# A change to a kernel

A Trainium2 kernel in Tile. Each change is traced through the code before it is run; then its result is given, and at the end why.

## The inputs

From the reference program:

~~~python
D_MODEL = 2048
BATCH = 1
SEQ = 1024
DEPTH = 1
GRID_W = 64
PLE_DIM = 256
D_ATTN = 1024
N_HEADS = 8
N_KV_HEADS = 2
HEAD_DIM = D_ATTN // N_HEADS
ROPE_THETA = 10000.0
Q_BLOCK = 128
D_SSM = 1024
SSM_GROUP = 16
N_SSM_GROUPS = D_SSM // SSM_GROUP
SSM_STATE = 64
DT_MIN = 0.001
DT_MAX = 0.1
D_MIX = D_ATTN + D_SSM
D_KV = N_KV_HEADS * HEAD_DIM
IN_SPLITS = (D_ATTN, D_KV, D_KV, D_ATTN, D_SSM, D_SSM)
D_IN = sum(IN_SPLITS)
EPS = 1e-6
kernel_name = "hybrid_gqa_axialrope_bis5_block"
~~~

The reference program's inputs, by name, type and shape:

~~~text
x: float32 [1, 1024, 2048]
p: float32 [1, 1, 1024, 256]
norm_mix: float32 [1, 2048]
w_in: float32 [1, 2048, 4608]
q_norm: float32 [1, 128]
k_norm: float32 [1, 128]
ssm_a_re: float32 [1, 2, 64, 64]
ssm_a_im: float32 [1, 2, 64, 64]
ssm_log_dt: float32 [1, 2, 64]
ssm_b_re: float32 [1, 2, 64, 64, 16]
ssm_b_im: float32 [1, 2, 64, 64, 16]
ssm_c_re: float32 [1, 2, 64, 16, 64]
ssm_c_im: float32 [1, 2, 64, 16, 64]
ssm_d: float32 [1, 1024]
w_glu: float32 [1, 1024, 2048]
b_glu: float32 [1, 2048]
w_out: float32 [1, 2048, 2048]
norm_ple: float32 [1, 2048]
w_ple_gate: float32 [1, 2048, 2048]
w_ple_proj: float32 [1, 256, 2048]
norm_final: float32 [2048]
~~~

## The kernel

This version passes the check below. Parts that the changes do not touch are left out, as marked.

~~~python
import math
from contextlib import ExitStack
import concourse.bass as bass
import concourse.tile as tile
from concourse import mybir
from concourse.masks import make_identity
from concourse._compat import with_exitstack
F32 = mybir.dt.float32
F32R = mybir.dt.float32r
I32 = mybir.dt.int32
ALU = mybir.AluOpType
AF = mybir.ActivationFunctionType
AX = mybir.AxisListType
SEQ = 1024
# ... lines 15 to 42 left out
def ssm_params(nc, pool, are, aim, ldt, sgn, prm_a, prm_b):
# ... lines 44 to 50 left out
    def tt(a, b, op, out=None, eng=nc.vector):
        out = new() if out is None else out
        ops.append(lambda: eng.tensor_tensor(g(out), g(a), g(b), op))
# ... lines 54 to 56 left out
    def ts(a, s1, op0, s2=None, op1=None, out=None):
        out = new() if out is None else out
        if s2 is None:
            ops.append(lambda: nc.vector.tensor_scalar(g(out), g(a), s1, None, op0))
        else:
            ops.append(lambda: nc.vector.tensor_scalar(g(out), g(a), s1, s2, op0, op1))
        return out
    def stt(a, s, b, op0, op1, out=None):
        out = new() if out is None else out
        ops.append(lambda: nc.vector.scalar_tensor_tensor(g(out), g(a), s, g(b), op0, op1))
# ... lines 67 to 74 left out
    def pow2(n):
        t = ts(n, 127.0, ALU.add, 8388608.0, ALU.mult)
        i = new(I32)
        ops.append(lambda: nc.vector.tensor_copy(g(i), g(t)))
# ... lines 79 to 98 left out
    def copy(out, a, eng=nc.vector):
        ops.append(lambda: eng.tensor_copy(g(out), g(a)))
    def power(re, im, k, rot):
        pl = nc.gpsimd
        n = 1 << k
        if k == 0:
            ops.append(lambda: pl.memset(prm_a[:, :, re], 1.0))
            ops.append(lambda: pl.memset(prm_a[:, :, im], 0.0))
# ... lines 107 to 113 left out
        by = [Lazy(lambda i=i: g(rot[:, i])[:, :, None].to_broadcast(sh)) for i in range(2)]
# ... lines 115 to 132 left out
    half = ts(k, 0.5, ALU.mult)
    d = tt(half, rnd(half), ALU.subtract)
# ... lines 135 to 144 left out
    for _ in range(3):
# ... lines 146 to 160 left out
    ops.append(lambda: pl.tensor_scalar(prm_a[:, :, P_G : P_G + 8], prm_a[:, :, P_G + 16 : P_G + 24], -1.0, None, ALU.mult))
# ... lines 162 to 167 left out
    ops.append(lambda: nc.vector.reciprocal(g(rden), g(den)))
# ... lines 169 to 174 left out
    ops.append("table a")
    e0 = pair()
    ops.append(lambda: nc.vector.memset(g(e0[:, 0]), 1.0))
    ops.append(lambda: nc.vector.memset(g(e0[:, 1]), 0.0))
# ... lines 179 to 190 left out
    for a, b in ((P_E + 16, P_E), (P_W, P_W + 16), (P_W + 8, P_W + 8)):
        ops.append(lambda a=a, b=b: nc.vector.tensor_scalar(
            prm_b.get()[:, :, b : b + 8], prm_b.get()[:, :, a : a + 8], -1.0, None, ALU.mult))
    ops.append("table b")
    return ops
class Kernel:
# ... lines 197 to 203 left out
    W_DMA, W_SPLIT = 4, 2
    SSM_PERIOD = 13
    def __init__(self, ctx, tc, ins, out):
        self.tc, self.nc, self.ctx = tc, tc.nc, ctx
        self.i, self.out = ins, out
        def pool(name, **kw):
            return ctx.enter_context(tc.tile_pool(name=name, **kw))
        self.const = pool("const", bufs=1)
        self.big = pool("big", bufs=self.NBIG)
        self.wp = pool("wp", bufs=4)
        self.sm = pool("sm", bufs=1)
        self.ps = pool("ps", bufs=1, space=bass.MemoryType.PSUM)
# ... lines 216 to 218 left out
    def bg(self, gen):
        self.bgs.append(gen)
    def tick(self):
        self.nt += 1
        for g in list(self.bgs):
            try:
                next(g)
            except StopIteration:
                self.bgs.remove(g)
        if self.fq and self.fq[0][0] <= self.nt and (not self.paced or self.nt % 5 != 4):
            self.fill(*self.fq.pop(0)[1:])
# ... lines 230 to 241 left out
        return self.ps.tile([128, SEQ], F32, name=name, tag="A", bufs=2)
    def psC(self, name, shape=(128, 512)):
        return self.ps.tile(list(shape), F32, name=name, tag="C", bufs=4)
    @staticmethod
    def half(h):
        return slice(512 * h, 512 * h + 512)
    def split(self, H, L, src, scale=None):
        nc = self.nc
        if scale is None:
            nc.scalar.copy(H, src)
            nc.vector.tensor_tensor(L, src, H.bitcast(F32), ALU.subtract)
        else:
            nc.scalar.activation(H, src, AF.Copy, scale=scale)
            nc.vector.scalar_tensor_tensor(L, src, scale, H.bitcast(F32), ALU.mult, ALU.subtract)
    def split_pool(self, H, L, src):
        nc = self.nc
        nc.gpsimd.tensor_copy(H, src)
        nc.gpsimd.tensor_tensor(L, src, H.bitcast(F32), ALU.subtract)
# ... lines 260 to 291 left out
    def w_plan(self):
        q = []
        def tile_(w, nk):
            q.extend((w[:, 128 * j : 128 * min(j + 4, nk)], min(4, nk - j)) for j in range(0, nk, 4))
        w_in = self.i["w_in"]
        first = self.order[:2]
        for j in range(4):
            for kind, n in first:
                q.append((w_in[self.COL[kind] + n, :, self.half(j)], 4))
        for kind, n in self.order[2:]:
            tile_(w_in[self.COL[kind] + n], KD)
        self.w_end = len(q)
        for _ in range(2):
# ... lines 305 to 310 left out
    def w_dma(self):
        src, k = self.wq[len(self.w_raw)]
        raw = self.wp.tile([128, 512], F32, name="wraw", tag="wraw", bufs=3)
        self.nc.sync.dma_start(raw[:, : k * 128], src)
        self.w_raw.append(raw)
    def w_split(self):
        n = len(self.w_hl)
        k = self.wq[n][1]
        H = self.wp.tile([128, 4, 128], F32R, name="wH", tag="wH", bufs=4)
        L = self.wp.tile([128, 4, 128], F32R, name="wL", tag="wL", bufs=4)
        self.split(H[:, :k], L[:, :k], self.w_raw[n].rearrange("p (k m) -> p k m", m=128)[:, :k])
        self.w_raw[n] = None
        self.w_hl.append((H, L))
    def w_next(self):
        n = self.wi
        while len(self.w_raw) < min(n + self.W_DMA + 1, self.w_end):
# ... lines 327 to 329 left out
        while len(self.w_hl) < min(n + self.W_SPLIT + 1, self.w_end):
# ... lines 331 to 335 left out
    def sw_plan(self):
# ... lines 337 to 342 left out
        ):
            for pr in pairs:
                self.su.append([w[n][:, 128 * k : 128 * k + 512] for n in pr for k in (k0, k0 + 4)])
        self.sr, self.shl, self.sg = {}, {}, 0
    def sw_dma(self, u, blocks):
        if u < len(self.su):
            for j in blocks:
                r = self.bk.tile([128, 512], F32, name="sraw", tag="sraw", bufs=6)
# ... lines 351 to 354 left out
            self.sr[o] = self.wp.tile([128, 512], F32, name="wraw", tag="wraw", bufs=3)
        eng = self.nc.vector if 18 <= u < 23 else self.nc.gpsimd
        eng.tensor_tensor(self.sr[o], self.sr[a], self.sr[b], op)
    def sw_prep(self, g):
# ... lines 359 to 363 left out
        H = self.wp.tile([128, 4, 128], F32R, name="wH", tag="wH", bufs=4)
        L = self.wp.tile([128, 4, 128], F32R, name="wL", tag="wL", bufs=4)
        raw = self.sr[src].rearrange("p (k m) -> p k m", m=128)
        hp = self.ps.tile([128, 4, 128], F32, name="hp", tag="A", bufs=2)
        self.nc.scalar.copy(H, raw)
        self.nc.scalar.copy(hp, H.bitcast(F32))
        self.nc.vector.tensor_tensor(L, raw, hp, ALU.subtract)
        self.shl[g] = (H, L)
# ... lines 372 to 374 left out
        elif i == 1:
            self.sw_sum(u, A11, A11, A21, ALU.subtract)
            del self.sr[A21]
        elif i == 2:
            self.sw_sum(u, A12, A12, S2, ALU.subtract)
            del self.sr[S2]
        elif i == 3:
            del self.sr[A11]
            self.sw_dma(u + 1, (0, 1))
        elif i == 4:
            del self.sr[S1]
        elif i == 5:
# ... lines 387 to 390 left out
    def sw_next(self):
# ... lines 392 to 396 left out
        return self.shl.pop(g)
    def consts(self):
# ... lines 399 to 409 left out
        self.ones = c.tile([128, 128], F32, name="ones")
        nc.gpsimd.memset(self.ones, 1.0)
        self.dT = c.tile([64, NG], F32, name="dT")
        self.rope_t = c.tile([128, 2, 64], F32, name="rope_t")
        self.Bm = []
        for j in range(2):
            t = c.tile([128, 2, 2, 48], F32, name=f"Bm{j}")
            nc.gpsimd.memset(t, 0.0)
            self.Bm.append(t)
        self.rq = c.tile([128, NH * T], F32, name="rq")
        self.rqs = c.tile([128, NH * T], F32, name="rqs")
        self.rk = c.tile([128, T], F32, name="rk")
        self.ev = c.tile([128, T], F32, name="ev")
        self.xsq = c.tile([128, SEQ], F32, name="xsq")
    def scratch(self):
        def d(name, shape=(128, SEQ)):
            return self.dr.tile(list(shape), F32, name=name)
        self.d_u = [d(f"d_u{n}", (T, 128, C)) for n in range(8)]
        self.d_y = [d(f"d_y{n}", (T, 128, C)) for n in range(8)]
        self.d_ga = [d(f"d_ga{n}") for n in range(8)]
        self.d_gs = [d(f"d_gs{n}") for n in range(8)]
        self.d_q = [d(f"d_q{n}") for n in range(NH)]
        self.d_k = [d(f"d_k{n}") for n in range(NKV)]
        self.d_v = [d(f"d_v{n}") for n in range(NKV)]
        self.d_o = [d(f"d_o{n}") for n in range(NH)]
        self.d_y2 = [d(f"d_y2_{n}") for n in range(8)]
        self.d_ms = [d(f"d_ms{n}") for n in range(8)]
        self.d_p = [d(f"d_p{n}") for n in range(KD)]
        self.d_h = [d(f"d_h{n}") for n in range(KD)]
        self.d_t = [[d(f"d_t{s}_{k}", (2, 128, SEQ)) for k in range(4)] for s in range(4)]
        self.d_g = [d(f"d_g{n}") for n in range(KD)]
        self.d_pa = d("d_pa", (128, NG, NPA))
        self.d_pb = d("d_pb", (128, NG, NPB))
    def x_dma(self, k):
        if k >= KD:
            return
        xt = self.xp.tile([128, SEQ], F32, name="xraw", tag="xraw", bufs=5)
        for s in [self.half(0), self.half(1)] if k == 0 else [slice(0, SEQ)]:
            self.nc.sync.dma_start(xt[:, s], self.i["xT"][k][:, s])
        self.xraw.append(xt)
    def x_split(self, k):
        H = self.b4(f"hH{k}", dt=F32R)
        L = self.b4(f"hL{k}", dt=F32R)
        self.hH.append(H)
        self.hL.append(L)
        for s in [self.half(0), self.half(1)] if k == 0 else [slice(0, SEQ)]:
            self.split(H[:, s], L[:, s], self.xraw[k][:, s], self.g_mix[:, k : k + 1])
    def x_sq(self, k):
        nc = self.nc
        xt = self.xraw[k]
        self.xraw[k] = None
        if k == 0:
            nc.scalar.activation(self.xsq, xt, AF.Square)
            return
        sq = self.xp.tile([128, SEQ], F32, name="xq", tag="xq", bufs=2)
        nc.scalar.activation(sq, xt, AF.Square)
        nc.vector.tensor_tensor(self.xsq, self.xsq, sq, ALU.add)
    def x_rstd(self):
        self.rstd = self.xsq
        pc = self.colsum([self.xsq[:, self.half(h)] for h in range(2)])
        yield
        self.rsqrt(pc, DM, self.rk)
        self.nc.vector.tensor_scalar(self.ev, pc, EPS / DM, EPS * EPS, ALU.mult, ALU.add)
        dg = [self.spread(self.rk[:, 4 * h : 4 * h + 4]) for h in range(2)]
        for _ in range(4):
            yield
        for h in range(2):
            r = self.rows(dg[h])
            self.nc.vector.tensor_copy(self.xsq[:, self.half(h)], r)
        yield
    def mm_k(self, ps, w, kk, k):
        nc = self.nc
        H, L = w
        rH, rL = self.hH[k], self.hL[k]
        for h in range(2):
            s = self.half(h)
            nc.tensor.matmul(ps[h], H[:, kk, :], rH[:, s], start=(k == 0), stop=False)
            nc.tensor.matmul(ps[h], H[:, kk, :], rL[:, s], start=False, stop=False)
        for h in range(2):
            nc.tensor.matmul(ps[h], L[:, kk, :], rH[:, self.half(h)], start=False, stop=(k == KD - 1))
# ... lines 490 to 502 stand in the diff
        self.nc.vector.tensor_tensor(z, ps[h], self.rstd[:, self.half(h)], ALU.mult)
        return z, self.half(h)
    def fin_u(self, j, ps):
        for h in range(2):
            z, s = self.evac(ps, h)
            yield
            self.nc.sync.dma_start(
                self.d_u[j][4 * h : 4 * h + 4].rearrange("t f c -> f t c"), z.rearrange("p (t c) -> p t c", t=4)
            )
    def fin_gate(self, dst, ps):
        for h in range(2):
            z, s = self.evac(ps, h)
            self.nc.scalar.activation(z, z, AF.Silu)
            yield
            yield
            self.nc.sync.dma_start(dst[:, s], z)
    def fin_ga(self, j, ps):
        return self.fin_gate(self.d_ga[j], ps)
    def fin_gs(self, j, ps):
        return self.fin_gate(self.d_gs[j], ps)
    def fin_v(self, j, ps):
        nc = self.nc
        zs = [self.evac(ps, h) for h in range(2)]
        for _ in range(8):
            yield
        os_ = []
        for z, s in zs:
            pc = self.psC("vtr")
            for b in range(4):
                nc.tensor.transpose(pc[:, 128 * b : 128 * b + 128], z[:, 128 * b : 128 * b + 128], self.ident)
            o = self.t2k("tq")
            nc.scalar.copy(o, pc)
            os_.append((o, s))
            yield
        for o, s in os_:
            yield
            nc.sync.dma_start(self.d_v[j][:, s], o)
    def rope_ap(self, which, p, h):
        n = p.stop - p.start
        if p.start < 64:
            return self.rope_t[p, which, 0:16][:, None, :, None].to_broadcast((n, 4, 16, 8))
        a = self.rope_t[p, which, 32 * h : 32 * h + 32].rearrange("p (t j) -> p t j", t=4)
        return a[:, :, None, :].to_broadcast((n, 4, 16, 8))
    def rope(self, z, dst):
        nc = self.nc
        def v4(a):
            return a.rearrange("p (t b j) -> p t b j", t=4, j=8)
        t2 = self.t2k("t4", (128, SEQ))
        for a in range(4):
            b = a ^ 1
            nc.sync.dma_start(t2[32 * b : 32 * b + 32], z[32 * a : 32 * a + 32])
        for _ in range(4):
            yield
        for h in range(2):
            s = self.half(h)
            for p in (slice(0, 64), slice(64, 128)):
                nc.vector.tensor_tensor(v4(t2[p, s]), v4(t2[p, s]), self.rope_ap(1, p, h), ALU.mult)
                nc.vector.tensor_tensor(v4(z[p, s]), v4(z[p, s]), self.rope_ap(0, p, h), ALU.mult)
                yield
            nc.vector.tensor_tensor(z[:, s], z[:, s], t2[:, s], ALU.add)
        yield
        yield
        nc.sync.dma_start(dst, z)
    def evac_qk(self, ps, g):
        nc = self.nc
        z = self.t2k("zz", (128, SEQ))
        sq = [self.t2k("tq") for _ in range(2)]
        for h in range(2):
            nc.scalar.activation(z[:, self.half(h)], ps[h], AF.Copy, scale=g)
        for h in range(2):
            nc.scalar.activation(sq[h], ps[h], AF.Square)
        return z, sq
    def fin_q(self, j, ps):
        nc = self.nc
        z, sq = self.evac_qk(ps, self.g_q)
        yield
        yield
        thread = self.rope(z, self.d_q[j])
        for _ in range(7):
            next(thread)
            yield
        pc = self.colsum(sq)
        next(thread)
        yield
        nc.vector.tensor_copy(self.rq[:, T * j : T * j + T], pc)
        yield from thread
# ... lines 589 to 592 left out
    def fin_k(self, j, ps):
        nc = self.nc
        z, sq = self.evac_qk(ps, self.g_k)
        for _ in range(7):
# ... lines 597 to 601 left out
        for _ in range(9):
            yield
        for h in range(2):
            s = self.half(h)
# ... lines 606 to 608 left out
        yield from self.rope(z, self.d_k[j])
    def params(self, pool):
# ... lines 611 to 626 left out
        ):
            if op == "table a":
                nc.sync.dma_start(self.d_pa, prm_a)
                for _ in range(12):
                    yield
            elif op == "table b":
# ... lines 633 to 706 left out
    def ssm(self):
# ... lines 708 to 715 left out
        for _ in range(9):
            yield
        WT = self.ssm_WT(E)
        for _ in range(3):
# ... lines 720 to 725 left out
        for b in range(nb):
# ... lines 727 to 789 left out
            for _ in range(2):
# ... lines 791 to 796 left out
            for _ in range(2):
# ... lines 798 to 826 left out
    def load_split(self, name, src, raw, pool=False):
        H, L = self.b4(name + "H", dt=F32R), self.b4(name + "L", dt=F32R)
        raw = self.t2k(raw, (128, SEQ))
        self.nc.sync.dma_start(raw, src)
        yield
        for h in range(2):
            yield
            s = self.half(h)
            if pool:
                self.split_pool(H[:, s], L[:, s], raw[:, s])
            else:
                self.split(H[:, s], L[:, s], raw[:, s])
        self.att[name] = (H, L)
# ... lines 840 to 843 left out
    def attn_scores(self, b):
# ... lines 845 to 848 left out
        S = self.psA(f"S{h}_{t}")
        qs = slice(C * t, C * t + C)
        for n in range(2):
            s = self.half(n)
            nc.tensor.matmul(S[:, s], qH[:, qs], kH[:, s], start=True, stop=False)
            nc.tensor.matmul(S[:, s], qH[:, qs], kL[:, s], start=False, stop=False)
        for n in range(2):
            s = self.half(n)
# ... lines 857 to 874 left out
    def attn_tr(self, P, PT, bi):
        nc = self.nc
        for hf in range(2):
            pc = self.psC("ptr", (128, 4, 128))
            for b in range(4):
                nc.tensor.transpose(pc[:, b], P[:, 512 * hf + 128 * b : 512 * hf + 128 * b + 128], self.ident)
            H, L = PT[hf]
            o = slice(128 * bi, 128 * bi + 128)
            nc.scalar.copy(H[:, :, o], pc)
            nc.vector.tensor_tensor(L[:, :, o], pc, H[:, :, o].bitcast(F32), ALU.subtract)
    def attn_pv(self, o, PT, h, hf):
        nc = self.nc
        vH, vL = self.att[f"v{h // REP}"]
        H, L = PT[hf]
        for k in range(4):
            kt = 4 * hf + k
            ks = slice(128 * kt, 128 * kt + 128)
            nc.tensor.matmul(o, vH[:, ks], H[:, k], start=(kt == 0), stop=False)
            nc.tensor.matmul(o, vH[:, ks], L[:, k], start=False, stop=False)
            nc.tensor.matmul(o, vL[:, ks], H[:, k], start=False, stop=(kt == 7))
    def attn_first(self):
# ... lines 896 to 898 left out
        yield from self.load_split("k0", self.d_k[0], "zz")
        yield from self.load_split("q0", self.d_q[0], "t4")
        yield from self.load_split("v0", self.d_v[0], "zz")
        self.load_ga(0)
    def attn_next(self, h):
        if h % REP == 0:
            yield from self.load_split(f"k{h // REP}", self.d_k[h // REP], "zz", True)
            yield from self.load_split(f"v{h // REP}", self.d_v[h // REP], "t4", True)
        yield from self.load_split(f"q{h}", self.d_q[h], "zz" if h % 2 else "t4", True)
        self.load_ga(h)
    def attention(self):
        nc = self.nc
        NB = NH * T
        P, PT = {}, {}
        for b in range(NB + 4):
            if b < NB:
                h, t = b // T, b % T
                if t == 1 and h + 1 < NH:
                    self.bg(self.attn_next(h + 1))
                st = self.attn_scores(b)
            if 1 <= b <= NB:
                pm = P[b - 1]
                nc.vector.reciprocal(pm[1][:, 3:4], pm[1][:, 2:3])
            if b < NB:
                self.attn_max(*st)
            self.tick()
            c = b - 2
            if 0 <= c < NB:
                if c % 2 == 0:
                    PT[c // 2] = [
                        (self.b4("PTH", (128, 4, 256), F32R), self.b4("PTL", (128, 4, 256), F32R)) for _ in range(2)
                    ]
                self.attn_tr(P.pop(c)[0], PT[c // 2], c % 2)
            if 1 <= b <= NB:
                self.attn_norm(*P[b - 1])
            if b < NB:
                P[b] = self.attn_exp(*st)
            yield b
            c = b - 4
            if c >= 0:
                h, pr = c // T, (c % T) // 2
                if c % 2 == 0:
                    self.o_ps = self.psC("pv", (128, 256))
                self.attn_pv(self.o_ps, PT[c // 2], h, c % 2)
                if c % 2 == 1:
                    del PT[c // 2]
                    ga = self.att[f"ga{h}"]
                    s = slice(256 * pr, 256 * pr + 256)
                    nc.vector.tensor_tensor(ga[:, s], self.o_ps, ga[:, s], ALU.mult)
                    if pr == 3:
                        nc.sync.dma_start(self.d_o[h], ga)
            self.tick()
    def hl(self, name):
        return self.b4(name, (128, 2, 512), F32R)
    def put(self, X, key, src, gain=None, pool=False, wait=6):
        x = self.hl("st")
        self.nc.sync.dma_start(x[:, 1].bitcast(F32), src)
        self.fq.append((self.nt + wait, X, key, x, gain, pool))
    def fill(self, X, key, x, gain, pool):
        if pool:
            self.split_pool(x[:, 0], x[:, 1], x[:, 1].bitcast(F32))
        else:
            self.split(x[:, 0], x[:, 1], x[:, 1].bitcast(F32), gain)
        X[key] = (x[:, 0], x[:, 1])
    def y_prep(self, js, tiles):
# ... lines 964 to 966 left out
        for _ in range(5):
# ... lines 968 to 975 left out
    def t_make(self, s, src, four, k_wait, lag, gain=None):
        gp = self.nc.gpsimd
        for _ in range(13 if gain is not None else 0):
            yield
        def src_parts(a, n):
            return [a] if n == 1 else [a[:, self.half(0)], a[:, self.half(1)]]
        for k in range(4):
# ... lines 983 to 986 left out
            b = [x for p in two for t in p for x in ([t] if len(p) == 2 else [t[:, self.half(0)], t[:, self.half(1)]])]
            for _ in range(k_wait):
# ... lines 989 to 1002 left out
            for _ in range(lag):
# ... lines 1004 to 1007 left out
    def four_cyc(self):
        return [[self.cyc(), self.cyc()] for _ in range(2)]
# ... lines 1010 to 1028 left out
    def unit(self, X, thread, nxt, hook):
        nc = self.nc
        for i in range(7):
            H, L = self.sw_next()
            ps = self.psC("pr")
            for k in range(4):
# ... lines 1035 to 1038 left out
                nc.tensor.matmul(ps, H[:, k], x[0], start=(k == 0), stop=False)
                nc.tensor.matmul(ps, H[:, k], x[1], start=False, stop=False)
                nc.tensor.matmul(ps, L[:, k], x[0], start=False, stop=(k == 3))
                self.tick()
            thread.send(ps)
            if i == 3 and nxt is not None:
                next(nxt)
            hook(i)
    def later(self, n, *dmas):
        for _ in range(n):
# ... lines 1049 to 1051 left out
    def u_glu(self, n):
        nc = self.nc
        h0, h1 = self.half(0), self.half(1)
        bv, bg = self.b_glu[:, n : n + 1], self.b_glu[:, n + 8 : n + 9]
# ... lines 1056 to 1059 left out
        gs = self.bk.tile([128, SEQ], F32, name="cx", tag="cx", bufs=4)
        nc.sync.dma_start(gs, self.d_gs[n])
        ps = yield
        u1 = self.t2k("tz")
        nc.scalar.copy(u1, ps)
        ps = yield
# ... lines 1066 to 1068 left out
        ps = yield
        nc.vector.tensor_tensor(u1, ps, u1, ALU.add)
        ps = yield
        u2 = self.t2k("tz")
        nc.vector.tensor_tensor(u2, ps, u1, ALU.add)
        ps = yield
# ... lines 1075 to 1077 left out
        def half_1():
            yield
            nc.scalar.activation(g1, g1, AF.Sigmoid, bias=bg)
            yield
            nc.gpsimd.tensor_tensor(v(g1), v(g1), rev(gs[:, h1]), ALU.mult)
            for _ in range(5):
                yield
            nc.vector.tensor_tensor(v(gs[:, h1]), rev(u1), rev(g1), ALU.mult)
        def half_0():
            yield
            nc.scalar.activation(u2, u2, AF.Sigmoid, bias=bg)
# ... lines 1089 to 1091 left out
            for _ in range(5):
                yield
            nc.sync.dma_start(self.d_ms[n], gs)
        self.bg(half_1())
        ps = yield
        nc.vector.tensor_tensor(u1, ps, u1, ALU.add)
        ps = yield
        nc.vector.tensor_tensor(u2, ps, u2, ALU.add)
        self.bg(half_0())
        yield
    def u_out(self, m, src, dst, sq):
        nc = self.nc
        h0, h1 = self.half(0), self.half(1)
        r = []
        for j in range(2):
            t = self.bk.tile([128, SEQ], F32, name="cx", tag="cx", bufs=4)
            nc.sync.dma_start(t, src[2 * m + j])
            r.append(t)
        def add(x, h, u):
            nc.gpsimd.tensor_tensor(x[:, h], x[:, h], u, ALU.add)
        def done(x, h, ps):
            self.bg(close(x, h, ps))
        def close(x, h, ps):
            for _ in range(3):
                yield
            nc.vector.tensor_tensor(x[:, h], ps, x[:, h], ALU.add)
            if not sq:
                return
            yield
            yield
            acc = self.xsq[:, h]
            if m == 0 and x is r[0 if h is h0 else 1]:
                nc.scalar.activation(acc, x[:, h], AF.Square)
            else:
                s2 = self.t2k("tq")
                nc.scalar.activation(s2, x[:, h], AF.Square)
                yield
                nc.gpsimd.tensor_tensor(acc, acc, s2, ALU.add)
        ps = yield
        u1 = self.t2k("tz")
        nc.scalar.copy(u1, ps)
        add(r[0], h0, u1)
        ps = yield
        done(r[0], h0, ps)
        ps = yield
        nc.vector.tensor_tensor(u1, ps, u1, ALU.add)
        ps = yield
        u2 = self.t2k("tz")
        nc.vector.tensor_tensor(u2, ps, u1, ALU.add)
        add(r[1], h1, u2)
        add(r[1], h0, u2)
        ps = yield
        nc.vector.tensor_tensor(u1, ps, u1, ALU.add)
        add(r[0], h1, u1)
        done(r[1], h1, ps)
        ps = yield
        done(r[0], h1, ps)
        self.bg(self.later(8, (dst[2 * m], r[0])))
        ps = yield
        done(r[1], h0, ps)
        self.bg(self.later(8, (dst[2 * m + 1], r[1])))
        yield
    def u_gate(self, m):
        nc = self.nc
        h0, h1 = self.half(0), self.half(1)
        r = [self.bk.tile([128, SEQ], F32, name="cx", tag="cx", bufs=4) for _ in range(2)]
        ps = yield
        u1 = self.t2k("tz")
        nc.scalar.copy(u1, ps)
        ps = yield
        nc.vector.tensor_tensor(r[0][:, h0], ps, u1, ALU.add)
        ps = yield
        nc.vector.tensor_tensor(u1, ps, u1, ALU.add)
        ps = yield
        u2 = self.t2k("tz")
        nc.vector.tensor_tensor(u2, ps, u1, ALU.add)
        ps = yield
        nc.vector.tensor_tensor(u1, ps, u1, ALU.add)
        nc.vector.tensor_tensor(r[1][:, h1], ps, u2, ALU.add)
        ps = yield
        nc.vector.tensor_tensor(r[0][:, h1], ps, u1, ALU.add)
        self.bg(self.later(8, (self.d_g[2 * m], r[0])))
        ps = yield
# ... lines 1175 to 1181 stand in the diff
                H, L = self.w_next()
            while k not in xs:
                assert self.bgs or self.fq
                self.tick()
            x = xs[k]
            nc.tensor.matmul(ps, H[:, k % 4], x[0], start=(k == 0), stop=False)
            nc.tensor.matmul(ps, H[:, k % 4], x[1], start=False, stop=False)
# ... lines 1189 to 1194 stand in the diff
        pc = self.colsum([self.xsq[:, self.half(h)] for h in range(2)])
        yield
        self.rsqrt(pc, DM, self.rk[:, 0:8])
        dg = [self.spread(self.rk[:, 4 * h : 4 * h + 4]) for h in range(2)]
        for _ in range(10):
            yield
        for h in range(2):
# ... lines 1202 to 1214 stand in the diff
        if last:
# ... lines 1216 to 1222 stand in the diff
            s2 = self.t2k("tq")
            nc.scalar.activation(s2, hp, AF.Square)
            nc.gpsimd.tensor_tensor(acc, acc, s2, ALU.add)
        if hf == 1 and n % 3 == 2:
            nc.scalar.activation(hp, hp, AF.Copy, scale=self.g_fin[:, n : n + 1])
    def finish(self, hf, hs, acc):
        nc = self.nc
        if hf == 0:
            for _ in range(5):
                yield
        pc = self.colsum([acc])
        if hf == 1:
            part = self.t2k("tq", (128, 4))
            nc.vector.tensor_scalar(part, pc, 1.0, None, ALU.mult)
            pc = self.colsum([self.last_sq])
            nc.vector.tensor_tensor(part, pc, part, ALU.add)
            pc = part
        yield
        yield
        self.rsqrt(pc, DM, self.rk[:, 0:4])
        dg = self.spread(self.rk[:, 0:4])
        for _ in range(5):
            yield
        r = self.rows(dg)
        nc.scalar.copy(acc, r)
        for n in range(16):
            g = self.g_fin[:, n : n + 1]
            if hf == 1 and n % 3 == 2:
                nc.gpsimd.tensor_tensor(hs[n], hs[n], acc, ALU.mult)
            else:
                nc.vector.scalar_tensor_tensor(hs[n], hs[n], g, r if hf == 1 else acc, ALU.mult, ALU.mult)
            if hf == 0:
                self.bg(self.later(4, (self.out[n][:, self.half(hf)], hs[n])))
                yield
                yield
                continue
            eng = nc.scalar if n % 2 else nc.sync
            eng.dma_start(self.out[n][:, self.half(hf)], hs[n])
    def p_load(self, hf, pT):
        raw = []
        for k in range(2):
            t = self.bk.tile([128, 512], F32, name="cx", tag="cx", bufs=4)
            self.nc.sync.dma_start(t, self.i["pT"][k][:, self.half(hf)])
            raw.append(t)
        yield
        yield
# ... lines 1269 to 1274 stand in the diff
        for k in ks:
            self.put(hg, k - 8, self.d_h[k][:, self.half(hf)], self.g_ple[:, k : k + 1], wait=wait)
    def gate(self, hf, hg, pT, nxt):
        nc = self.nc
        sl = self.half(hf)
        hs = []
        acc = self.t2k(("zz", "t4")[hf])
        def load(n):
            x = self.bk.tile([128, 2, 512], F32, name="cx", tag="cx", bufs=4)
# ... lines 1284 to 1306 stand in the diff
        xT = [self.i["xT"][n] for n in range(KD)]
        stages = [
            (self.d_y2, self.u_glu),
            (self.d_o, lambda m: self.u_out(m, xT, self.d_p, False)),
            (self.d_ms, lambda m: self.u_out(m, self.d_p, self.d_h, True)),
            (self.d_h, self.u_gate),
        ]
        hg, pT = {}, {}
        self.paced = True
        units = [(s, u, stages[s][1](u)) for s in range(4) for u in range(8)]
        next(units[0][2])
        nX = {}
        for n, (s, u, thread) in enumerate(units):
            def hook(i):
                if n == 0 and i == 0:
                    self.put_product(X, 6, 0, self.d_y2)
                if u < 7:
                    if u == 6 and i == 6:
                        if s < 3:
                            self.put_product(nX, 0, s + 1, stages[s + 1][0])
                        else:
                            self.w_end = len(self.wq)
                            self.w_dma()
                            self.put_h(hg, 0, range(8, 13))
                elif s < 3:
                    if i < 6:
                        self.put_product(nX, i + 1, s + 1, stages[s + 1][0], wait=8)
                else:
                    if i == 0:
                        self.put_h(hg, 0, range(13, 16), wait=8)
                    elif i == 1:
                        self.w_dma()
                        self.w_dma()
                    elif i == 5:
                        for _ in range(2):
                            self.w_split()
                        self.bg(self.p_load(0, pT))
            if u == 1 and s < 2:
                self.bg(self.t_make(s + 1, stages[s + 1][0], self.four_sm, 14, 8))
            elif u == 3 and s == 2:
                self.bg(self.t_make(3, self.d_h, self.four_sm, 12, 6, self.g_ple))
            elif u == 1 and s == 3:
                self.bg(self.h_rstd())
            self.unit(X, thread, units[n + 1][2] if n + 1 < len(units) else None, hook)
            if u == 7:
                X, nX = nX, {}
        while self.bgs:
            self.tick()
        self.paced = False
        nxt = ({}, {})
        self.gate(0, hg, pT, nxt)
        self.gate(1, *nxt, None)
    COL = {"q": 0, "k": 8, "v": 10, "ga": 12, "u": 20, "gs": 28}
    order = [("u", j) for j in range(8)]
    for _a, _b in zip(
        [("k", 0), ("k", 1), ("v", 0), ("v", 1)] + [("q", j) for j in range(NH)],
        [("ga", j) for j in range(8)] + [("gs", j) for j in range(4)],
    ):
        order += [_a, _b]
    order += [("gs", j) for j in range(4, 8)]
    def run(self):
        self.hH, self.hL, self.xraw, self.att = [], [], [], {}
        self.consts()
        self.scratch()
        self.w_plan()
        self.sw_plan()
        first = [self.psA2("zf0"), self.psA2("zf1")]
        xpool = self.tc.tile_pool(name="xp", bufs=1)
        self.xp = xpool.__enter__()
        self.w_dma()
        self.x_dma(0)
        self.w_dma()
        self.x_dma(1)
        self.x_dma(2)
        self.x_dma(3)
        self.w_split()
        self.x_split(0)
        self.w_split()
        self.x_split(1)
        self.x_sq(0)
        for k in range(KD):
            if k % 4 == 0:
                w = [self.w_next(), self.w_next()]
            for n in range(2):
                self.mm_k(first[n], w[n], k % 4, k)
            self.x_dma(k + 4)
            if k + 2 < KD:
                self.x_split(k + 2)
            if k + 1 < KD:
                self.x_sq(k + 1)
        xpool.__exit__(None, None, None)
        prm_pool = self.tc.tile_pool(name="prm", bufs=1)
        pool = prm_pool.__enter__()
        params = self.params(pool)
        next(params)
        third = [self.psC("zt0"), self.psC("zt1")]
        kind, j = self.order[2]
        for k in range(KD):
            if k % 4 == 0:
                w = self.w_next()
            self.mm_k(third, w, k % 4, k)
            if k == 10:
                self.bg(params)
            if k == 1:
                self.bg(self.x_rstd())
            if k == 8:
                for n in range(2):
# ... lines 1414 to 1419 stand in the diff
                prm_pool.__exit__(None, None, None)
                ssm_pool = self.tc.tile_pool(name="ssm", bufs=1)
                self.sp = ssm_pool.__enter__()
                self.ssm_gen = self.ssm()
                self.bg(self.ssm_gen)
            if i == len(self.order) - 4:
                assert self.ssm_gen not in self.bgs
                self.bg(self.attn_first())
                self.bg(self.y_prep((6, 7), [self.b4("y6"), self.b4("y7")]))
# ... lines 1429 to 1439 stand in the diff
            elif b == NB - 6:
                assert tm not in self.bgs
                ssm_pool.__exit__(None, None, None)
                self.bk = self.ctx.enter_context(self.tc.tile_pool(name="bk", bufs=1))
                self.put_product(X, 0, 0, self.d_y2, pool=True, wait=2)
                self.sw_dma(0, range(4))
            elif b == NB - 4 or b == NB - 2:
                self.put_product(X, (b - NB + 6) // 2, 0, self.d_y2, pool=True, wait=2)
            elif b == NB:
                self.put_product(X, 3, 0, self.d_y2, wait=2)
            elif b == NB + 1:
                self.put_product(X, 4, 0, self.d_y2, wait=2)
            elif b == NB + 2:
                self.sw_prep(0)
            elif b == NB + 3:
                self.sw_prep(1)
        self.put_product(X, 5, 0, self.d_y2, wait=6)
        self.back(X)
        self.drain()
@with_exitstack
def kernel_body(ctx: ExitStack, tc: tile.TileContext, ins: dict, out: bass.AP):
    with tc.manual_schedule():
        Kernel(ctx, tc, ins, out).run()
def layout(inputs):
    import numpy as np
    a = {k: np.asarray(v) for k, v in inputs.items()}
    def tok(m):
        d = m.shape[-1]
        return m.reshape(C, T, d).transpose(2, 1, 0).reshape(d // 128, 128, SEQ)
    def w(m):
        k, n = m.shape
        return m.reshape(k // 128, 128, n // 128, 128).transpose(2, 1, 0, 3).reshape(n // 128, 128, k)
    def vec(v):
        return v.reshape(-1, 128).T
    def st(m):
        return m.transpose(0, 2, 1).reshape(128, NG)
    r = {}
    r["xT"] = tok(a["x"][0])
    r["pT"] = tok(a["p"][0, 0])
    r["w_in"] = w(a["w_in"][0])
    r["w_glu"] = w(a["w_glu"][0])
    r["w_out"] = w(a["w_out"][0])
    r["w_gate"] = w(a["w_ple_gate"][0])
    r["w_proj"] = w(a["w_ple_proj"][0])
    r["vec"] = np.concatenate(
        [
            vec(a["norm_mix"][0]),
            vec(a["norm_ple"][0]),
            vec(a["norm_final"]),
            vec(a["b_glu"][0]),
            vec(a["q_norm"][0]),
            vec(a["k_norm"][0]),
            np.zeros((128, 14), np.float32),
        ],
        axis=1,
    )
    r["dT"] = a["ssm_d"][0].reshape(NG, 16).T
    r["a_re"] = st(a["ssm_a_re"][0])
    r["a_im"] = st(a["ssm_a_im"][0])
    r["ldt"] = np.repeat(a["ssm_log_dt"][0][:, None, :], 64, axis=1).reshape(128, NG)
    b = lambda m: m.transpose(0, 2, 1, 3).reshape(128, NG, 16)
    c = lambda m: m.transpose(0, 3, 1, 2).reshape(128, NG, 16)
    r["bc"] = np.stack(
        [b(a["ssm_b_re"][0]), b(a["ssm_b_im"][0]), c(a["ssm_c_re"][0]), c(a["ssm_c_im"][0])], axis=2
    )
    inv = 10000.0 ** (-np.arange(32, dtype=np.float64) / 32)
    row = np.zeros((32, 64))
    row[:, :16] = inv[:, None] * np.arange(16)[None, :]
    colp = inv[:, None] * (np.arange(8)[:, None] + 8 * np.arange(8)[None, :]).reshape(1, 64)
    ang = np.concatenate([row, row, colp, colp], axis=0)
    sg = np.repeat(np.array([-1.0, 1.0, -1.0, 1.0]), 32)[:, None]
    r["rope"] = np.stack([np.cos(ang), np.sin(ang) * sg], axis=1).astype(np.float32)
    return {k: np.ascontiguousarray(v) for k, v in r.items()}
def unlayout(o):
    import numpy as np
    return np.ascontiguousarray(o.reshape(DM, T, C).transpose(2, 1, 0).reshape(1, SEQ, DM))
_INS = ["xT", "pT", "w_in", "w_glu", "w_out", "w_gate", "w_proj", "vec", "dT", "a_re", "a_im", "ldt", "bc", "rope"]
def kernel(**inputs):
    import concourse.bacc as _bacc
    import concourse.tile as _tile
    from concourse import mybir as _mybir
    from concourse.bass_utils import run_bass_kernel_spmd as _run
# ... lines 1522 to 1524 left out
    for name in _INS:
        arr = laid[name]
        arrays[f"in_{name}_dram"] = arr
        aps[name] = nc.dram_tensor(
            f"in_{name}_dram", arr.shape, _mybir.dt.from_np(arr.dtype), kind="ExternalInput"
        ).ap()
    out = nc.dram_tensor("out_0_dram", (KD, 128, SEQ), _mybir.dt.float32, kind="ExternalOutput").ap()
# ... lines 1532 to 1535 left out
~~~

## The check

Each version is built for the chip and then run in the instruction-level simulator with its race detector on. The run must end, and the outputs must be finite and agree with the reference within bounds. A version can fail by a data race, a semaphore race, a deadlock, NaN or inf, wrong values, a read of memory that it has not written, or a refusal by the build. The simulator fills memory that was never written with NaN and refuses most reads of bytes that still belong to an earlier tile. Tile gives a tile its slot at its first write; tiles of one tag take their slots in the order in which the code first writes them, while other ready work may be reordered; a deadlock over slots is found when the kernel is built.

## Change 1, to the kernel above

~~~diff
--- before.py
+++ after.py
@@ -490,13 +490,15 @@
     def psA2(self, name):
         t = self.psA(name)
         return [t[:, 0:512], t[:, 512:1024]]
-    def inproj(self, kind, n, ps=None):
+    def inproj(self, kind, n, ps=None, at=()):
         ps = self.psA2(f"z{kind}{n}") if ps is None else ps
         for k in range(KD):
             if k % 4 == 0:
                 w = self.w_next()
             self.mm_k(ps, w, k % 4, k)
             self.tick()
+            if k in at:
+                next(at[k])
         self.bg(getattr(self, "fin_" + kind)(n, ps))
     def evac(self, ps, h):
         z = self.t2k("tz")
@@ -1175,7 +1177,7 @@
         nc.vector.tensor_tensor(r[1][:, h0], ps, u2, ALU.add)
         self.bg(self.later(8, (self.d_g[2 * m + 1], r[1])))
         yield
-    def mm_half(self, ps, nk, xs):
+    def mm_half(self, ps, nk, xs, each=None):
         nc = self.nc
         for k in range(nk):
             if k % 4 == 0:
@@ -1189,6 +1191,8 @@
             nc.tensor.matmul(ps, L[:, k % 4], x[0], start=False, stop=(k == nk - 1))
             if k % 2:
                 self.tick()
+                if each:
+                    each(k)
     def h_rstd(self):
         for _ in range(8):
             yield
@@ -1202,13 +1206,17 @@
             self.nc.scalar.copy(self.xsq[:, self.half(h)], self.rows(dg[h]))
     def fin_g(self, hf, n, pg, pp, ho, gp, hp, acc):
         nc = self.nc
+        last = hf == 1 and n == 15
         t = self.t2k("tz")
         nc.vector.tensor_tensor(t, pg, gp, ALU.add)
         nc.vector.tensor_tensor(t, t, self.xsq[:, self.half(hf)], ALU.mult)
+        if not last:
+            yield
         nc.scalar.activation(t, t, AF.Sigmoid)
-        last = hf == 1 and n == 15
         if last:
             nc.scalar.activation(self.rk[:, 0:1], self.ones[:, 0:1], AF.Sqrt)
+        else:
+            yield
         nc.vector.tensor_tensor(t, pp, t, ALU.mult)
         eng = nc.vector if last else nc.gpsimd
         eng.tensor_tensor(hp, ho, t, ALU.add)
@@ -1216,7 +1224,9 @@
             self.last_sq = self.t2k("tq")
             nc.scalar.activation(self.last_sq, hp, AF.Square)
             return
-        yield
+        t = None
+        for _ in range(2):
+            yield
         if n == 0:
             nc.scalar.activation(acc, hp, AF.Square)
         else:
@@ -1269,6 +1279,7 @@
         for k in range(2):
             H, L = (self.bk.tile([128, 512], F32R, name="sraw", tag="sraw", bufs=6) for _ in range(2))
             self.split(H, L, raw[k])
+            raw[k] = None
             pT[k] = (H, L)
             yield
     def put_h(self, hg, hf, ks, wait=4):
@@ -1284,23 +1295,28 @@
             nc.sync.dma_start(x[:, 0], self.d_h[n][:, sl])
             nc.sync.dma_start(x[:, 1], self.d_g[n][:, sl])
             return x
-        x = load(0)
+        xs = {}
+        def each(k):
+            if k == 1 and n == 0:
+                xs[0] = load(0)
+            elif k == 5 and n < 15:
+                xs[n + 1] = load(n + 1)
+            if k == 3 and hf == 0 and n >= 8:
+                self.put_h(nxt[0], 1, [n])
         for n in range(16):
             if n % 2 == 0:
                 hp = self.b4(f"h{hf}_{n}", (128, 2, 512))
             pg = self.psC("pg")
-            if hf == 0 and n == 13:
-                self.put_h(nxt[0], 1, range(8, 16))
-            y = load(n + 1) if n < 15 else None
-            self.mm_half(pg, 8, hg)
+            self.mm_half(pg, 8, hg, each)
             pp = self.psC("pp")
             self.mm_half(pp, 2, pT)
             hs.append(hp[:, n % 2])
+            x = xs.pop(n)
             self.bg(self.fin_g(hf, n, pg, pp, x[:, 0], x[:, 1], hs[n], acc))
-            x = y
-        if hf == 0:
-            self.bg(self.p_load(1, nxt[1]))
-        else:
+            x = None
+            if (hf, n) == (0, 13):
+                self.bg(self.p_load(1, nxt[1]))
+        if hf == 1:
             self.drain()
         self.bg(self.finish(hf, hs, acc))
     def back(self, X):
@@ -1414,6 +1430,8 @@
                     self.bg(getattr(self, "fin_" + self.order[n][0])(self.order[n][1], first[n]))
             self.tick()
         self.bg(getattr(self, "fin_" + kind)(j, third))
+        self.W_DMA, self.W_SPLIT = 5, 3
+        attn = self.attention()
         for i, (kind, j) in enumerate(self.order[3:]):
             if i == 5:
                 assert params not in self.bgs
@@ -1429,11 +1447,11 @@
             elif i >= len(self.order) - 7:
                 m = 2 * (i - len(self.order) + 7)
                 self.bg(self.y_prep((m, m + 1), [self.t2k("zz", (128, SEQ)), self.t2k("t4", (128, SEQ))]))
-            self.inproj(kind, j)
+            self.inproj(kind, j, at={13: attn} if i == len(self.order) - 4 else {})
         self.drain()
         X = {}
         NB = NH * T
-        for b in self.attention():
+        for b in attn:
             if b == 3:
                 tm = self.t_make(0, self.d_y2, self.four_cyc, 4, 4)
                 self.bg(tm)
~~~

### Trace

1. The diff, hunk by hunk.
- `inproj` gains `at`, which advances a generator after the tick at a given k. It touches the PSUM tag "A" (2 slots) through whatever the generator allocates.
- `mm_half` gains `each`, called on odd k after `self.tick()`.
- `fin_g` gains two yields before the product and one more before the square. Tags tz, tq, C, cx and `acc` are touched.
- `p_load` drops `raw[k]` after its split.
- `gate` moves `load` and `put_h` into `each`, and starts `p_load(1, nxt[1])` after n = 13 instead of after the loop. Tags cx (4), sraw (6) and `b4` are touched.
- `run` sets `W_DMA, W_SPLIT = 5, 3`, makes `attn` early, advances it once at k = 13 of the last in-projection, then iterates the same object.

2. Early attention. `order` has 8 + 24 + 4 = 36 entries, `order[3:]` has 33, so i = 32 is the last trip and `at={13: attn}` applies there only. `attn_first` joins the background in that same trip, ahead of the 14 ticks for k = 0..13. `load_split` spends one yield after its DMA and two in its loop, so k0 is stored at the 4th resume and q0 at the 7th. Lines 896 to 898 could add waits and are left out; seven spare ticks remain for them. `for b in attn` then begins at b = 1. The printed branches start at `if b == 3`, so no b == 0 action is lost.

3. PSUM tag "A" at that moment. The last `inproj` owns one slot. The previous trip's `fin_gate` evacuates half 0 on its first tick and half 1 on its third, long before k = 13, so its slot is free for S of block 0. The order among engines is Tile's own dependency tracking. How `attn_max` and `attn_exp` allocate is left out, so their slots cannot be counted here.

4. Weight prefetch. In steady state `w_next(n)` has raws through n+5 and splits through n+2 before its own split, so n+3, n+4, n+5 are live: three slots of wraw, equal to `bufs=3`. The split tiles are n..n+3: four slots of wH, equal to `bufs=4`, and tile n-1's matmuls are issued before `w_next(n)`. At the change of constants raws reach n+5 while splits stand at n+1, which makes four live raws unless the unseen body lines 327 to 329 split first. Even so the waiting party is a load on the sync queue, and the split of n+2 on ScalarE and VectorE depends only on a raw already requested. That wait does not close a cycle by itself.

5. `fin_g` ticks. One n gives four ticks in pg (k = 1, 3, 5, 7) and one in pp. `fin_g(n)` started after n runs: tick 1 reads pg, tick 2 sigmoid, tick 3 reads pp and writes hp, tick 4 nothing, tick 5 square. pg(n+2) comes after tick 5, so the four C slots hold pg and pp of two trips. For hf = 0, `finish` yields five times and takes `colsum([acc])` on its 6th resume, after the 5th-tick square of n = 15. For hf = 1, n = 14 finishes within n = 15's five ticks and n = 15 itself takes no yield. The sums are complete.

6. Tag cx. `load(0)` is at n = 0, k = 1, and `load(n + 1)` at k = 5 of each n < 15. `xs.pop(n)` therefore always finds its key. At n = 14, tick 1, x13 and x14 plus the two raws of `p_load(1)` fill four slots. At k = 5, after tick 3, `load(15)` needs a slot. Tick 3 has already issued the last reads of x13 and split raw[0], both earlier in code. That place closes.

7. `put_h`. n = 8..15 at k = 3 yields keys 0..7 for `nxt[0]`, once each, and `mm_half` ticks while a key is missing. `d_h` was written by the earlier stage. The b4 total cannot be formed since `NBIG` is left out.

8. Tag sraw. Does the earlier `p_load(1)` fit? `pT` of hf = 0 holds H and L for two k: four tiles, all read by `self.mm_half(pp, 2, pT)` on every n through 15. `p_load(1)` is queued after n = 13. Its resumes in n = 14 are:
- k = 1: the two loads.
- k = 3: the second yield.
- k = 5: H, L for k = 0, tiles five and six.
- k = 7: H, L for k = 1, tiles seven and eight.

The tag has `bufs=6`. Tiles seven and eight need the slots of old `pT[0]`, which pp of n = 14 and pp of n = 15 still read, both later in the code. Formerly `p_load(1)` was queued after the loop, past the last of those reads.

9. Does anything free those slots without the blocked instruction? Tile seven's first write is `nc.scalar.copy(H, src)` in `split`, on ScalarE. It must follow the pp matmul of n = 15. Three weight groups serve each n: 42, 43, 44 for n = 14 and 45, 46, 47 for n = 15, counted from the start of the gate's groups. At k = 4 of n = 14, `w_next` is at 43 and has split through 46. Group 47, which pp of n = 15 needs, is split by `w_next` at 44, at pp of n = 14, after the k = 7 tick. That split also opens with `nc.scalar.copy` on ScalarE.

10. So in code order ScalarE holds copy(H7), then copy of group 47. The Trainium skill's PSUM page states that the ScalarE queue is strict FIFO. The first waits for a PE matmul that needs the second: a closed cycle. The body stands under `with tc.manual_schedule()`, which names an order kept as written. If the builder instead lifts the ready split of 47 past the blocked copy, the cycle opens, and the printed lines do not settle that.

11. Forecast. The sraw shortage, 4 + 4 tiles against 6 slots with the older four still to be read, is the one certain overlap. It should surface as a slot deadlock at the build. The alternative is a pass through reordering. The rest (attention start, PSUM C, cx) closes or rests on left-out lines.

Verdict before the run: it deadlocks (chance of passing: 27 in 100).

### Result

The version deadlocked.

~~~text
DeadlockException: Deadlock detected!
Tile sraw_19050 (needed by I-19052, InstTensorCopy from kernel.py::251) is waiting for a slot of tag 'sraw' (without tag= or offset=, a tile's tag is its name) of pool 'bk' (bufs=6); all of that tag's slots are held by sraw_18079, sraw_18080, sraw_18086, sraw_18087, sraw_19037, sraw_19038.
Tile wraw_19071 (needed by I-19072, InstDMACopy from kernel.py::314) is waiting for a slot of tag 'wraw' (without tag= or offset=, a tile's tag is its name) of pool 'wp' (bufs=3); all of that tag's slots are held by wraw_18993, wraw_19023, wraw_19055.
If the tiles on a line above must be live at the same time, raise bufs= for their tag or give some of them another tag.
  line 1550, in kernel: with _tile.TileContext(nc) as tc:
~~~

## Trying a fix

Steps 8 and 9 found it: `sraw_19050` is tile seven, blocked by four old `pT` tiles (18079 to 18087) and two new ones (19037, 19038); `wraw_19071` waits behind it. Queuing after n = 14 would still split before the last `pp`, so n = 15 is the earliest that does not.

~~~diff
--- before.py
+++ after.py
@@ -1315,5 +1315,5 @@
             self.bg(self.fin_g(hf, n, pg, pp, x[:, 0], x[:, 1], hs[n], acc))
             x = None
-            if (hf, n) == (0, 13):
+            if (hf, n) == (0, 15):
                 self.bg(self.p_load(1, nxt[1]))
         if hf == 1:
~~~

All reads of the old `pT` now precede the second split, so six `sraw` slots suffice, as before the change. The new risk is `cx` in `gate(1)`: x15, two raws and x0 fill its four slots at k = 1, and the k = 5 tick frees x15 and `raw[0]` before `load(1)`. The key for `pp` of n = 0 is ready after k = 7. A hidden fault in the new `fin_g` timing or weight prefetch remains possible but less likely. Chance of passing: 82 in 100.

The patched version passed the check.

The run confirms that queueing `p_load(1, nxt[1])` after n = 15 breaks the cycle and that no second fault was hidden in the check; the patched version was not run on a chip. It gives up one part of the change, the early loads and both early splits of the second half's `pT`: `p_load(1, nxt[1])` is again queued past the last read of the old `pT`, as before the change. That `wraw_19071` waits behind the blocked copy is likely, since lines of `w_next` are left out.

## Why change 1 failed

The rule is that a tile's first write waits for the last read of the tile whose slot it takes, so under `manual_schedule` that read must not need, directly or through other engines, that write itself or anything written later on the writer's own engine. It comes from `bufs=6`, the written order under `manual_schedule` and the message; the Trainium skill's PSUM page adds that ScalarE's queue is strict FIFO. Before the change `p_load` was queued after the loop, past the last read of the old `pT`.

On a chip. The build stops while the instructions are being ordered, so no program exists and nothing reaches a chip.

The trace in hindsight. Steps 8 to 10 hold and decided it.

Step 10 left open whether the builder "lifts the ready split of 47 past the blocked copy"; the deadlock settles that it does not.

Step 4's momentary four live raws rested on left-out lines. The message does not blame that place, and the patched version keeps those constants and passes. Steps 2, 3 and 7 also leaned on left-out lines (`attn_first`'s start, `attn_max`, `NBIG`).

To carry over. When a prefetch that fills a shared tag is moved earlier, count the old tiles still to be read plus the new ones against `bufs`. If it overflows, check whether those remaining reads need an instruction written later on the engine that would block.
